# A change to a kernel

A Trainium2 kernel in raw Bass. Each change is traced through the code before it is run; then its result is given, and at the end why.

## The inputs

From the reference program:

~~~python
D_MODEL = 1024
BATCH = 1
SEQ = 512
DEPTH = 2
GRID_W = 64
CTX_LEN = 256
N_AB = (DEPTH + 1) // 2
N_C = DEPTH // 2
A_HEADS = 8
A_KV_HEADS = 2
A_HEAD_DIM = 64
A_WIDTH = A_HEADS * A_HEAD_DIM
A_KV_WIDTH = A_KV_HEADS * A_HEAD_DIM
WINDOW = 128
Q_BLOCK = WINDOW
ROPE_BASE = 10000.0
B_WIDTH = D_MODEL // 2
CONV_W = 3
AB_IN_WIDTH = 2 * A_WIDTH + 2 * A_KV_WIDTH + 4 * B_WIDTH
AB_OUT_WIDTH = A_WIDTH + B_WIDTH
C_HEADS = 8
C_KEY_DIM = 128
C_VAL_DIM = D_MODEL // C_HEADS
C_F_WIDTH = C_HEADS * C_KEY_DIM
C_I_WIDTH = C_HEADS * C_VAL_DIM
C_IN_WIDTH = 3 * C_F_WIDTH + 2 * C_I_WIDTH
CHUNK = 32
DEEPNORM_ALPHA = (2 * DEPTH) ** 0.25
DEEPNORM_BETA = (8 * DEPTH) ** -0.25
LN_EPS = 1e-5
RMS_EPS = 1e-6
HEAD_DIM = 64
N_ATTN_HEADS = 8
N_KV_GROUPS = 2
GQA_RATIO = N_ATTN_HEADS // N_KV_GROUPS
ATTN_WIDTH = N_ATTN_HEADS * HEAD_DIM
N_MLP_GROUPS = 8
MLP_WIDTH = N_MLP_GROUPS * HEAD_DIM
MIX_WIDTH = ATTN_WIDTH + MLP_WIDTH
KV_WIDTH = N_KV_GROUPS * HEAD_DIM
N_BRANCH = 3
def setup_inputs(seed=0):
    out = dict(first_inputs(seed))
    for name, value in second_inputs(seed + 1).items():
        if name != "x":
            out[name + "_2"] = value
    return out
def setup_inputs(seed=0):
    import zlib
    import numpy as np
    out = dict(_drawn_inputs(seed))
    spreads = {}
    factors = {'ctx': 4.593,
     'sink_ab': 64.0,
     'gnorm_c': 8.0,
     'cmp_b1_2': 3.194,
     'gmlp_ln_g_2': 4.847,
     'gmlp_ln_b_2': 24.143,
     'conv_b_2': 2.672,
     'ple_norm_g_2': 7.341,
     'cmp_b2_2': 2.941}
    for name, (base, spread) in spreads.items():
        noise = np.random.default_rng([zlib.crc32(name.encode()), seed]).standard_normal(out[name].shape)
        drawn = base * np.exp(spread * noise) if base else spread * noise
        out[name] = __import__('jax').numpy.asarray(drawn.astype(out[name].dtype))
    for name, factor in factors.items():
        out[name] = (out[name] * factor).astype(out[name].dtype)
    return out
~~~

## The kernel

This version passes the check below. Parts that the changes do not touch are left out, as marked.

~~~python
import numpy as np
from contextlib import ExitStack
import concourse.bass as bass
from concourse import mybir
P = 128
D = 1024
L = 512
LC = 256
T = L + LC
KT = D // P
HD = 64
NH = 8
# ... lines 13 to 16 left out
FF = 2816
FT = FF // P
NCMP = 31
UNIT = 2048
# ... lines 21 to 61 left out
class Sems:
    def __init__(self, nc, es, tag):
# ... lines 64 to 70 left out
        self.pe_tile = sem("pe_tile")
        self.act_out = sem("act_out")
        self.dve_out = sem("dve_out")
# ... lines 74 to 88 left out
        self.weights = sem("weights")
# ... lines 90 to 123 left out
        self.sigmoid = sem("sigmoid")
        self.kept = sem("kept")
        self.joined = sem("joined")
# ... lines 127 to 129 left out
def program(nc, d):
    f32, f32r, bf16 = mybir.dt.float32, mybir.dt.float32r, mybir.dt.bfloat16
    A = mybir.ActivationFunctionType
    O = mybir.AluOpType
    AX = mybir.AxisListType.X
    es = ExitStack()
    with es:
# ... lines 137 to 144 left out
        psb = es.enter_context(nc.psum_tensor("ps", [P, 8 * 512], f32))
        X = xb_[:, :].rearrange("p (k t) -> p k t", k=KT)
        PS = psb[:, :].rearrange("p (b n) -> p b n", b=8)
# ... lines 148 to 268 left out
        def stage_start():
# ... lines 270 to 281 left out
            with nc.Block() as block:
                @block.sync
                def _(sp):
# ... lines 285 to 295 left out
                    for i, ks in enumerate(chunks):
                        sp.dma_start(X[:, ks, 0:L], d["xT"][:, ks, :]).then_inc(x_arrived[i], 16)
                        sp.dma_start(X[:, ks, L:T], d["ctxT"][:, ks, :]).then_inc(x_arrived[i], 16)
# ... lines 299 to 355 left out
                    def link(ins):
                        steps[0] += 1
                        ins.then_inc(S.dve_step, 1)
                        dve.wait_ge(S.dve_step, steps[0])
# ... lines 360 to 458 left out
                    def link(ins):
                        steps[0] += 1
                        ins.then_inc(S.dve_step, 1)
                        dve.wait_ge(S.dve_step, steps[0])
# ... lines 463 to 506 left out
        def stage_ab_attention():
# ... lines 508 to 519 left out
            for n in range(NQ):
                loc = list(range(max(0, n - 1), min(NB - 1, n + 1) + 1)) if n < NB else []
                for rp in range(2):
                    G = 2 * n + rp
# ... lines 524 to 532 left out
            def region(u):
                G, part, cs, ks = units[u]
# ... lines 535 to 544 left out
            with nc.Block() as block:
# ... lines 546 to 549 left out
                def _(pe):
                    def scores(u):
                        G, part, cs, ks = units[u]
# ... lines 553 to 572 left out
                    def flip(u):
                        G, part, cs, ks = units[u]
# ... lines 575 to 582 left out
                    def mix(u):
                        G, part, cs, ks = units[u]
# ... lines 585 to 613 left out
                def _(act):
                    def exps(u):
                        G, part, cs, ks = units[u]
# ... lines 617 to 628 left out
                    def joint(G):
                        act.wait_ge(S.decays, G + 1)
                        nc.scalar.activation(parts(joint_w, G), parts(joint_w, G), A.Exp).then_inc(S.weights, 1)
                    def copy(u):
                        G, part, cs, ks = units[u]
# ... lines 634 to 659 left out
                def _(dve):
                    steps = [0]
                    def link(ins):
                        steps[0] += 1
                        ins.then_inc(S.dve_step, 1)
                        dve.wait_ge(S.dve_step, steps[0])
                    def shift(u):
                        G, part, cs, ks = units[u]
# ... lines 668 to 685 left out
                    def coefficients(G):
                        dve.wait_ge(S.probs, last_of[G] + 1)
                        dve.wait_ge(S.weights, G + 1)
# ... lines 689 to 695 left out
                    def norm(u):
                        G, part, cs, ks = units[u]
# ... lines 698 to 704 left out
                    def out(u):
                        G, part, cs, ks = units[u]
# ... lines 707 to 728 left out
        def stage_mid():
# ... lines 730 to 739 left out
            rstd, padded_, picks_ = c(T), c(KT * 32), c(2)
# ... lines 741 to 750 left out
            with nc.Block() as block:
                @block.sync
                def _(sp):
# ... lines 754 to 757 left out
                    def weights(n):
# ... lines 759 to 811 left out
                def _(pe):
# ... lines 813 to 845 left out
                    def mean(who):
                        if who:
                            pe.wait_ge(S.joined, 1)
# ... lines 849 to 952 left out
                def _(dve):
                    steps = [0]
                    def link(ins):
                        steps[0] += 1
                        ins.then_inc(S.dve_step, 1)
                        dve.wait_ge(S.dve_step, steps[0])
                    def join(i):
                        who, k = i // KT, i % KT
                        dve.wait_ge(S.pe_tile, i + 1)
                        x = X[:, k, spans[who]]
                        nc.vector.scalar_tensor_tensor(x, bank(i), modv(0, 2, who, k), x, O.mult, O.add)\
                            .then_inc(S.dve_out, 1)
# ... lines 965 to 978 left out
                    def norm(who, k):
                        x = X[:, k, spans[who]]
                        nc.vector.tensor_tensor(x, x, rstd[:, spans[who]], O.mult).then_inc(S.normed, 1)
# ... lines 982 to 1028 left out
                    nc.vector.tensor_tensor(total[:, 0:LC], total[:, 0:LC], X[:, 7, L:T], O.add).then_inc(S.joined, 1)
# ... lines 1030 to 1050 left out
        def stage_out1():
# ... lines 1052 to 1055 left out
            with nc.Block() as block:
# ... lines 1057 to 1085 left out
                def _(dve):
                    tiles_in.on_dve(dve)
                    for i in range(KT):
# ... lines 1089 to 1092 left out
                        nc.vector.scalar_tensor_tensor(X[:, i, 0:L], PS[:, 2 * (i % 4), :], modv(1, 2, 0, i),
                                                       X[:, i, 0:L], O.mult, O.add).then_inc(S.dve_out, 1)
        def stage_layer_norm(l, W, sq, tmp, start=None):
# ... lines 1096 to 1099 left out
            with nc.Block() as block:
# ... lines 1101 to 1119 left out
                def _(act):
                    for k in range(KT):
                        act.wait_ge(S.dve_out, k + 1)
                        nc.scalar.activation(sq[:, k, 0:W], X[:, k, 0:W], A.Square).then_inc(S.squares, 1)
# ... lines 1124 to 1180 left out
        def stage_c():
# ... lines 1182 to 1195 left out
            with nc.Block() as block:
# ... lines 1197 to 1205 left out
                def _(dve):
                    steps = [0]
                    def link(ins):
                        steps[0] += 1
                        ins.then_inc(S.dve_step, 1)
                        dve.wait_ge(S.dve_step, steps[0])
# ... lines 1212 to 1223 left out
                    def decays(t, dr):
# ... lines 1225 to 1227 left out
                        if t:
                            dve.wait_ge(S.keys, u - 1)
                            dve.wait_ge(S.weights, u - 1)
# ... lines 1231 to 1263 left out
                    def keys(h):
                        for lev in range(LEV):
# ... lines 1266 to 1273 left out
                            last = nc.vector.tensor_tensor(yr, br[:, :, 0:1].to_broadcast([P, n, B]), kr, O.subtract)
                        last.then_inc(S.levels_y, 1)
                    def states(h):
                        if h:
                            dve.wait_ge(S.chunk_out, NB * h)
                        dve.wait_ge(S.weights, 2 * h + 2)
# ... lines 1280 to 1293 left out
                    def weigh(h):
# ... lines 1295 to 1303 left out
                        nc.vector.tensor_tensor(zv_, zv_, q.unsqueeze(1).to_broadcast([P, LEV, L]), O.mult)\
                            .then_inc(S.levelled, 1)
                    def masks(h, n):
# ... lines 1307 to 1317 left out
                        nc.vector.copy_predicated(am[i % 2].rearrange("p (b c) -> p b c", b=4),
                                                  block_mask.bitcast(mybir.dt.uint32).rearrange("p (b c) -> p b c", b=4),
                                                  near_sum.unsqueeze(1).to_broadcast([P, 4, 32])).then_inc(S.summed, 1)
                    def scale(h):
# ... lines 1322 to 1324 left out
                        nc.vector.tensor_tensor(scaled_o.rearrange("p (n c) -> p n c", n=NB),
                                                PS[:, 7, :].rearrange("p (n c) -> p n c", n=NB),
                                                ssq[:, 2, h, :].unsqueeze(2).to_broadcast([P, NB, P]), O.mult)\
# ... lines 1328 to 1354 left out
                def _(act):
                    steps = [0]
                    def link(ins):
                        steps[0] += 1
                        ins.then_inc(S.act_step, 1)
                        act.wait_ge(S.act_step, steps[0])
# ... lines 1361 to 1398 left out
                    def decay_weights(h):
                        if h:
                            act.wait_ge(S.chunk_out, NB * h)
                        for dr in range(2):
                            act.wait_ge(S.exponents, 2 * h + dr + 1)
                            nc.scalar.activation(buf_eb[dr], buf_b[dr][:, 0:L], A.Exp).then_inc(S.weights, 1)
# ... lines 1405 to 1454 left out
                def _(pe):
# ... lines 1456 to 1479 left out
                    def flip_keys(h):
# ... lines 1481 to 1484 left out
                        for dr in range(2):
                            pe.wait_ge(S.state_keys, 2 * h + dr + 1)
                            for i, a in enumerate([L, L + P] + [b * P for b in order(dr)[0:2]]):
# ... lines 1488 to 1597 left out
        rstd = c(2 * L).rearrange("p (g t) -> p g t", g=2)
        cg = c(NCG)
        fbuf_at = c.at
        fbuf = c(KT * L).rearrange("p (k t) -> p k t", k=KT)
# ... lines 1602 to 1624 left out
        hid = c(FT * L).rearrange("p (j t) -> p j t", j=FT)
# ... lines 1626 to 1696 left out
        def layer2(layer):
            layer_now[0] = layer
            base = NU2 * layer
            xt = [X[:, k, 0:L] for k in range(KT)]
            def stage_front():
# ... lines 1702 to 1717 left out
                rms = rstd[:, 0, :]
                jobs = [("kvc", "D"), ("q0", "D"), ("q1", "D"), ("ksw", "D"), ("rot_q0", "D"), ("zv0", "A"),
# ... lines 1720 to 1722 left out
                at = {name: i for i, (name, _) in enumerate(jobs)}
# ... lines 1724 to 1730 left out
                def emptied(name):
                    who = jobs[at[name]][1]
                    return who, sum(w == who for _, w in jobs[:at[name] + 1])
                def both(v):
                    return v.unsqueeze(1).to_broadcast([P, 2, L])
                with nc.Block() as block:
# ... lines 1737 to 1754 left out
                    def _(pe):
                        def begin(name):
                            i = at[name]
                            if i >= 3:
                                who, n = emptied(jobs[i - 3][0])
# ... lines 1760 to 1799 left out
                        def rotate(name, tiles, n):
                            begin(name)
                            for s, x in enumerate(tiles):
# ... lines 1803 to 1897 left out
                        for n in range(NB):
                            m = constb("cmp")[:, n * 32:(n + 1) * 32].unsqueeze(1).to_broadcast([P, 8, 32])
# ... lines 1900 to 1904 left out
                        pe.wait_ge(S.weights, 1)
# ... lines 1906 to 1911 left out
                    def _(act):
# ... lines 1913 to 1917 left out
                        def finished(name):
                            act.wait_ge(S.pe_tile, at[name] + 1)
# ... lines 1920 to 1924 left out
                        for k in range(KT):
                            if k % 2 == 0:
                                nc.scalar.activation(squares_of[:, k:k + 2, :], X[:, k:k + 2, 0:L], A.Square)\
# ... lines 1928 to 1939 left out
                        for b in range(2):
                            finished(f"zv{b}")
# ... lines 1942 to 1950 left out
                        finished("gate")
# ... lines 1952 to 1958 left out
                        finished("fold")
# ... lines 1960 to 1964 left out
                        for i in range(NB):
                            last = nc.scalar.activation(gates[:, i, :], pair("fold")[:, 1, 24 * i:24 * i + 24],
                                                        A.Sigmoid, scale=rtok[:, i:i + 1])
# ... lines 1968 to 1976 left out
                        nc.scalar.activation(ef, ef, A.Exp).then_inc(S.weights, 1)
                        finished("vt")
# ... lines 1979 to 1982 left out
                        finished("turn")
# ... lines 1984 to 1986 left out
                    def _(dve):
                        steps = [0]
                        def link(ins):
                            steps[0] += 1
                            ins.then_inc(S.dve_step, 1)
                            dve.wait_ge(S.dve_step, steps[0])
                        def low(n):
                            stream2.split_low(dve, base + n)
                        def finished(name):
                            dve.wait_ge(S.pe_tile, at[name] + 1)
                        def scaled(name, dst):
                            finished(name)
                            nc.vector.tensor_tensor(dst, pair(name), both(rms), O.mult).then_inc(S.dve_out, 1)
                        def turn_by(name, x, cos, sin):
                            finished(name)
# ... lines 2002 to 2017 left out
                        nc.vector.tensor_tensor(wsT, wsT, const2("tri").unsqueeze(1).to_broadcast([P, NH, P]), O.mult)
# ... lines 2019 to 2026 left out
                        for a in range(2):
                            for g in range(2):
                                src = kvc[:, g, 16 * a:16 * a + 16 * NCMP].rearrange("p (n b) -> p b n", b=16)
                                last = nc.vector.tensor_tensor(
                                    blk4[:, 16 * a:16 * a + 16, g, 0:NCMP], src,
                                    pe_[:, 16 * a:16 * a + 16].unsqueeze(2).to_broadcast([P, 16, NCMP]), O.add)
# ... lines 2033 to 2063 left out
                        link(nc.vector.tensor_tensor(zv, zv, row("ln_g").unsqueeze(1).to_broadcast([P, NB, L]), O.mult))
# ... lines 2065 to 2069 left out
                        finished("w2")
                        dve.wait_ge(S.ready, 3)
                        for r in range(4):
                            rs = slice(32 * r, 32 * r + 32)
                            last = nc.vector.tensor_tensor(
                                vblk[rs, :, r * HD:(r + 1) * HD],
                                pair("w2")[rs, 1, 0:P].rearrange("p (g e) -> p g e", g=2),
                                row("b2v")[rs, :].unsqueeze(1).to_broadcast([32, 2, HD]), O.add)
                        last.then_inc(S.dve_out, 1)
                        finished("rot_c")
                        nc.vector.tensor_tensor(tmp[:, 0, 0:64], pair("rot_c")[:, 0, 0:64], const2("sinc"), O.mult)
                        link(nc.vector.tensor_tensor(kcT, kcT, const2("cosc"), O.mult))
                        for g in range(2):
                            hs, ks = slice(HD * g, HD * g + HD), slice(32 * g, 32 * g + 32)
                            last = nc.vector.tensor_tensor(kcB[hs, ks], kcT[hs, ks], tmp[hs, 0, ks], O.add)
                        last.then_inc(S.dve_out, 1)
                        def mlp(b):
                            name = f"mlp{b}"
                            finished(name)
                            js = slice(2 * b, 2 * b + 2)
                            bias = row("bs").rearrange("p (j t) -> p j t", j=NT4)
                            for j in (2 * b, 2 * b + 1):
                                last = nc.vector.tensor_tensor(
                                    vm[:, j, :].rearrange("p (c t) -> p c t", c=NB),
                                    pair(name)[:, j % 2, :].rearrange("p (c t) -> p c t", c=NB),
                                    bias[:, j, :].unsqueeze(1).to_broadcast([P, NB, P]), O.add)
# ... lines 2096 to 2101 left out
                        finished("cmp")
# ... lines 2103 to 2106 left out
                        nc.vector.scalar_tensor_tensor(ex, sc, ASCALE, st[:, 1, :].unsqueeze(2).to_broadcast([P, 32, 32]),
                                                       O.mult, O.add).then_inc(S.dve_out, 1)
                        dve.wait_ge(S.weights, 1)
# ... lines 2110 to 2116 left out
                        nc.vector.tensor_tensor(ex, ex, st[:, 3, :].unsqueeze(2).to_broadcast([P, 32, 32]), O.mult)\
                            .then_inc(S.probs, 1)
            def stage_attention():
# ... lines 2120 to 2139 left out
                with nc.Block() as block:
# ... lines 2141 to 2156 left out
                    def _(pe):
                        def scores(u):
# ... lines 2159 to 2162 left out
                            for c_, (r, s) in enumerate(combos):
# ... lines 2164 to 2166 left out
                            for g in range(2):
                                last = nc.tensor.matmul(
                                    r_[:, g, :].rearrange("p (c t) -> p c t", c=nc_)[:, :, n * P:w], constb("ident"),
                                    constb("up").unsqueeze(1).to_broadcast([P, nc_, P]), start=False, stop=True)
# ... lines 2171 to 2181 left out
                        def mix(u):
                            n, combos, nc_, w = shape(u)
                            pe.wait_ge(S.copied, 2 * u + 2)
                            for c_, (r, s) in enumerate(combos):
# ... lines 2186 to 2254 left out
                        def link(ins):
                            steps[0] += 1
                            ins.then_inc(S.dve_step, 1)
                            dve.wait_ge(S.dve_step, steps[0])
# ... lines 2259 to 2307 left out
            def stage_tail():
                S, N = stage_sems()
                u_wo, u_up, u_dn, u_p = [base + U2[n] for n in ("wo", "up", "down", "pleg")]
# ... lines 2311 to 2313 left out
                pT = hid[:, 8:10, :]
                pp = hid[:, 10:18, :]
                hs = fbuf[:, 0:4, :].rearrange("p (b s) t -> p b s t", b=2)
                hc = fbuf[:, 4:8, :].rearrange("p (b s) t -> p b s t", b=2)
                chunks = [range(0, 8), range(8, 16), range(16, FT)]
                res_gain = {"wo": "post_mix", "dn": "post_ffn"}
# ... lines 2320 to 2326 stand in the diff
                sum_bank = {"attn": 4, "mlp": 5, "wo0": 0, "wo1": 1, "up0": 2, "up1": 3, "dn0": 2, "dn1": 2, "ple": 3}
                pooled = {"attn": 0, "mlp": 0, "wo0": 3, "wo1": 5, "up0": 8, "up1": 11, "dn0": 14, "dn1": 16, "ple": 22}
# ... lines 2329 to 2334 stand in the diff
                    return PS[:, b, :].rearrange("p (h t) -> p h t", h=2)
                def half_bank(s, m):
                    return two(2 + 2 * s + m)
                def wo_banks(m, s=None):
                    if s is None:
                        return tile2(4 * m), tile2(4 * m + 2)
                    return two(4 * s + 2 * (m - 2)), two(4 * s + 2 * (m - 2) + 1)
                with nc.Block() as block:
                    @block.sync
                    def _(sp):
                        sp.sem_clear(N.range)
                        if layer == 0:
                            loads = small_loads(sp, S, 1)
                        stream2.load(sp, base + 16, u_dn + 8)
# ... lines 2349 to 2355 stand in the diff
                        if layer == 0:
                            sp.wait_ge(S.load, loads)
                    @block.gpsimd
                    def _(pool):
                        done = [0]
                        def add(k, ts):
# ... lines 2362 to 2384 left out
                    def _(pe):
                        def tile(u, h, out, ts, ks, first=True, last=True, ready=None, free=False):
                            wh, wl = [x.rearrange("p (k n) -> p k n", k=KT) for x in (high(u), low(u))]
                            hs_ = slice(h * P, (h + 1) * P)
                            for k in ks:
                                if ready is not None:
                                    pe.wait_ge(S.operand, ready + k % KT + 1)
                                ins = product3(out, wh[:, k % KT, hs_], wl[:, k % KT, hs_], ah[k % KT][:, ts],
                                               al[k % KT][:, ts], first and k == ks[0], last and k == ks[-1])
                                if free and k < ks[-1]:
# ... lines 2395 to 2403 left out
                        def project_out(u):
                            def unit(m, h, s=None):
                                ts = slice(0, L) if s is None else halves[s]
                                for i, bank in enumerate(wo_banks(m, s)):
# ... lines 2408 to 2415 left out
                            for s in range(2):
                                for m in (2, 3):
                                    stream2.ready(pe, u + m)
                                    pe.wait_ge(S.joined, s + 1)
# ... lines 2420 to 2423 left out
                        def project_down_end(u):
                            ks = chunks[2]
                            ready = SPLIT_DN + 16
                            for m in range(2):
                                stream2.ready(pe, u + m)
                                for h in range(2):
                                    last = tile(u + m, h, PS[:, 2 * m + h, :], slice(0, L), ks, False, True,
                                                ready if m + h == 0 else None)
                                last.then_inc(S.pe_tile, 1)
                            for s in range(2):
                                for m in (2, 3):
# ... lines 2435 to 2437 left out
                                    for h in range(2):
                                        last = tile(u + m, h, half_bank(s, m)[:, h, :], halves[s], ks)
# ... lines 2440 to 2445 left out
                        for s in range(2):
                            for j in range(2):
                                stream2.ready(pe, u_up + j)
                                if s == 0:
                                    pe.wait_ge(S.joined, 5 + j)
                                for h in range(2):
                                    last = tile(u_up + j, h, PS[:, PAIR[j] + h, halves[s]], halves[s], range(KT),
# ... lines 2453 to 2458 left out
                        for j in range(2, FT):
# ... lines 2460 to 2466 left out
                            for h in range(2):
                                last = tile(u_up + j, h, PS[:, PAIR[j % 4] + h, :], slice(0, L), range(KT),
                                            free=(j == FT - 1 and h == 1))
# ... lines 2470 to 2476 left out
                                for h in range(2):
                                    last = tile(u, h, PS[:, 2 * m + h, :], slice(0, L), chunks[v], v == 0, v == 1 and m >= 2,
                                                SPLIT_DN + KT * v if m + h == 0 else None, m == 3 and h == 1)
                                last.then_inc(S.pe_tile, 1)
                        project_down_end(u_dn + 8)
                        w = raw(u_p).rearrange("p (k n) -> p k n", k=2)
                        stream2.arrived(pe, u_p)
                        pe.wait_ge(S.load2, 16)
                        for j in range(KT):
                            if j >= 6:
                                pe.wait_ge(S.kept, j - 5)
                            for k in range(2):
# ... lines 2489 to 2495 stand in the diff
                            stream2.ready(pe, u_g + m)
                            if m < 3:
                                pe.wait_ge(S.kept, (4, 6, 8)[m])
                            if m == 3:
                                pe.wait_ge(S.res_root, sum_no["ple"])
# ... lines 2501 to 2507 stand in the diff
                    def _(act):
                        evicts = [0]
                        def finished(name):
                            act.wait_ge(S.pe_tile, job_no[name])
                        def split(n, name):
                            if name:
                                finished(name)
                            stream2.split_high(act, n)
                        def copy(m, ts, bank):
                            evicts[0] += 1
                            nc.scalar.activation(fbuf[:, 2 * m:2 * m + 2, ts], bank, A.Copy).then_inc(S.act_out, 1)
                        def square(m, ts):
                            nc.scalar.activation(sq[:, 2 * m:2 * m + 2, ts], fbuf[:, 2 * m:2 * m + 2, ts], A.Square)\
                                .then_inc(S.squares, 1)
                        def empty(name, m):
                            finished(name)
                            copy(m, slice(0, L), tile2(2 * m))
                            act.wait_ge(S.act_out, evicts[0])
                            square(m, slice(0, L))
                        def joined(n, m, s=None):
                            act.wait_ge(S.joined, n)
                            square(m, slice(0, L) if s is None else halves[s])
                        def root(name, g, ts, n=D):
                            act.wait_ge(S.sums, sum_no[name])
                            nc.scalar.activation(rstd[:, g, ts], PS[:, sum_bank[name], ts], A.Sqrt,
                                                 bias=const("eps")[:, 1:2], scale=1.0 / n).then_inc(S.res_root, 1)
                        def operand(name, s, k):
                            act.wait_ge(S.res_next, (2 * KT if name == "dn" else 0) + KT * s + k + 1)
                            nc.scalar.activation(ah[k][:, halves[s]], X[:, k, halves[s]], A.Copy,
                                                 scale=vec2(next_gain[name], k)).then_inc(S.rms_high, 1)
                        def next_squares(s):
                            for k in range(0, KT, 2):
                                nc.scalar.activation(sq[:, k:k + 2, halves[s]], X[:, k:k + 2, halves[s]], A.Square)\
                                    .then_inc(S.res_squares, 1)
                        def chunk(v):
                            act.wait_ge(S.ready, chunks[v][-1] + 1)
                            for k in chunks[v]:
                                if k % KT < KT - 1:
                                    act.wait_ge(S.mixed, 7 * v + k % KT + 1)
                                else:
                                    finished(("up21", "dn3", "dn7")[v])
                                nc.scalar.activation(ah[k % KT], hid[:, k, :], A.Copy).then_inc(S.rms_high, 1)
                        split(u_wo + 1, None)
                        for i, name in enumerate(("attn", "mlp")):
                            root(name, i, slice(0, L), L)
                        split(u_wo + 2, "wo0")
                        joined(1, 0)
                        split(u_wo + 3, "wo1")
                        joined(2, 1)
                        joined(3, 2, 0)
                        joined(4, 3, 0)
                        root("wo0", 0, halves[0])
                        for k in range(2):
                            operand("wo", 0, k)
                        split(u_up, "wo2B")
                        joined(5, 2, 1)
                        for k in range(2, KT):
                            operand("wo", 0, k)
                        joined(6, 3, 1)
                        split(u_up + 1, "wo3B")
                        next_squares(0)
                        root("wo1", 0, halves[1])
                        for k in range(KT):
                            operand("wo", 1, k)
                        next_squares(1)
# ... lines 2573 to 2575 left out
                        for j in range(FT):
                            if j == FT - 1:
                                chunk(0)
                            if j:
                                split(u_up + j + 2, jobs[up_done[j] - 1])
# ... lines 2581 to 2591 left out
                        for i in range(1, 8):
                            split(u_dn + i + 1, f"dn{i - 1}")
# ... lines 2594 to 2596 left out
                        for m in (2, 3):
                            copy(m, slice(0, L), tile2(2 * m))
# ... lines 2599 to 2602 left out
                        joined(7, 2, 0)
                        joined(8, 3, 0)
                        root("dn0", 0, halves[0])
                        for k in range(2):
                            operand("dn", 0, k)
                        split(u_g, "dn10B")
                        joined(9, 2, 1)
                        for k in range(2, KT):
                            operand("dn", 0, k)
                        joined(10, 3, 1)
                        def keep(j):
                            finished(f"p{j}")
                            nc.scalar.activation(pp[:, j, :], PS[:, P_BANK[j], :], A.Copy).then_inc(S.kept, 1)
# ... lines 2616 to 2636 stand in the diff
                        def link(ins):
                            steps[0] += 1
                            ins.then_inc(S.dve_step, 1)
                            dve.wait_ge(S.dve_step, steps[0])
                        def finished(name):
                            dve.wait_ge(S.pe_tile, job_no[name])
                        def inverse(name, g, ts):
                            dve.wait_ge(S.res_root, sum_no[name])
                            nc.vector.reciprocal(rstd[:, g, ts], rstd[:, g, ts]).then_inc(S.rms_root, 1)
                            dve.wait_ge(S.rms_root, sum_no[name])
                        def result(name, s, k):
                            if k == 0:
                                inverse(f"{name}{s}", 0, halves[s])
                            nc.vector.scalar_tensor_tensor(fbuf[:, k, halves[s]], fbuf[:, k, halves[s]],
                                                           vec2(res_gain[name], k), rstd[:, 0, halves[s]], O.mult, O.mult)\
                                .then_inc(S.res_scaled, 1)
                        def add(name, s, k):
                            dve.wait_ge(S.res_scaled, (2 * KT if name == "dn" else 0) + KT * s + k + 1)
                            x = X[:, k, halves[s]]
                            nc.vector.tensor_tensor(x, x, fbuf[:, k, halves[s]], O.add).then_inc(S.res_next, 1)
                        def operand(name, s, k):
                            first = SPLIT_UP if name == "wo" else SPLIT_G
                            dve.wait_ge(S.rms_high, first + KT * s + k + 1)
                            nc.vector.scalar_tensor_tensor(al[k][:, halves[s]], X[:, k, halves[s]],
                                                           vec2(next_gain[name], k), ah[k][:, halves[s]].bitcast(f32),
                                                           O.mult, O.subtract).then_inc(S.operand, 1)
                        def join(m, s):
                            finished(f"dn{8 + m}{'AB'[s]}")
                            v = fbuf[:, 2 * m:2 * m + 2, halves[s]]
                            nc.vector.tensor_tensor(v, v, half_bank(s, m), O.add).then_inc(S.joined, 1)
                        def meet(name, m, s=None):
                            finished(name)
                            ts = slice(0, L) if s is None else halves[s]
                            v, w = fbuf[:, 2 * m:2 * m + 2, ts], sq[:, 2 * m:2 * m + 2, ts]
                            for i, (out, bank) in enumerate(zip((v, w), wo_banks(m, s))):
                                r = rstd[:, i, ts]
                                last = nc.vector.tensor_tensor(out, bank, r.unsqueeze(1).to_broadcast([P, 2, r.shape[1]]),
                                                               O.mult)
                            link(last)
                            nc.vector.tensor_tensor(v, v, w, O.add).then_inc(S.joined, 1)
                        def half(name, s, weights):
                            for k in range(KT + 2):
# ... lines 2679 to 2681 left out
                                    add(name, s, k - 1)
                                if k >= 2:
                                    operand(name, s, k - 2)
                                if k == 3 and weights:
                                    split_low(dve, weights)
                                    if name == "dn":
                                        join(2, 1)
                                    else:
                                        meet("wo2B", 2, 1)
                                if k == 7 and weights:
                                    if name == "dn":
                                        join(3, 1)
                                    else:
                                        meet("wo3B", 3, 1)
                        def chunk(v):
                            for k in chunks[v]:
                                dve.wait_ge(S.rms_high, SPLIT_DN + k + 1)
                                nc.vector.tensor_tensor(al[k % KT], hid[:, k, :], ah[k % KT].bitcast(f32), O.subtract)\
                                    .then_inc(S.operand, 1)
                        split_low(dve, u_wo + 1)
                        inverse("attn", 0, slice(0, L))
                        inverse("mlp", 1, slice(0, L))
                        meet("wo0", 0)
                        split_low(dve, u_wo + 2)
                        split_low(dve, u_wo + 3)
                        meet("wo1", 1)
                        meet("wo2A", 2, 0)
                        meet("wo3A", 3, 0)
                        half("wo", 0, u_up)
                        split_low(dve, u_up + 1)
                        half("wo", 1, None)
                        split_low(dve, u_up + 2)
                        def scaled(j):
# ... lines 2715 to 2718 left out
                            nc.vector.tensor_tensor(hs[:, j % 2, :, :], tile2(PAIR[j % 4]),
                                                    rstd[:, 1, :].unsqueeze(1).to_broadcast([P, 2, L]), O.mult)\
# ... lines 2721 to 2725 left out
                        for j in range(FT):
                            if j == FT - 1:
# ... lines 2728 to 2732 left out
                            if 0 < j < FT - 1:
# ... lines 2734 to 2744 left out
                        gated(FT - 1)
# ... lines 2746 to 2748 left out
                                chunk(i // 4 + 1)
                        for m in range(9, 12):
                            split_low(dve, u_dn + m)
                        dve.wait_ge(S.act_out, 2)
                        join(2, 0)
                        join(3, 0)
# ... lines 2755 to 2773 stand in the diff
        stage_layer_norm(1, L, sq, fbuf[:, 0, :], first_loads)
        for layer in range(2):
            layer2(layer)
        S, N = stage_sems()
        with nc.Block() as block:
            @block.sync
            def _(sp):
                sp.dma_start(d["out"], X[:, :, 0:L]).then_inc(S.store, 16)
                sp.wait_ge(S.store, 16)
HEAD_COLUMNS = np.concatenate([np.arange(HD) + HD * h for t in range(NT4) for h in (t, t + 4)])
# ... lines 2784 to 2854 left out
def layout(i):
# ... lines 2856 to 2869 left out
    wo = f["w_out_ab"][0]
    ab_out = np.concatenate([wo[0:512][HEAD_COLUMNS], wo[512:]], axis=0)
# ... lines 2872 to 2880 left out
    for l in range(2):
        g = {k[:-2]: v[l] for k, v in f.items() if k.endswith("_2")}
        w = g["w_in"]
        q, kc, vc, ks, vs, kw, vw, zg, zu, zv = np.split(
            w, np.cumsum([512, 128, 128, 128, 128, 128, 128, 24, 512]), axis=1)
        win = np.concatenate([q[:, HEAD_COLUMNS], kc[:, :64], vc[:, :64], kc[:, 64:], vc[:, 64:], ks, kw, vs, vw,
                              zu, zv], axis=1)
        c1 = g["cmp_w1"].reshape(2, 4, 8, HD, 256).transpose(1, 0, 3, 2, 4).reshape(4, P, UNIT)
        wo = np.concatenate([g["w_o"][0:512][HEAD_COLUMNS], g["w_o"][512:]], axis=0)
        up = g["w_up"].reshape(D, 2, FT, P).transpose(0, 2, 1, 3).reshape(D, -1)
        dn = np.concatenate([g["w_down"], np.zeros((24 * P - FF, D), np.float32)])
        dn = dn.reshape(3, 8, P, 4, 256).transpose(0, 3, 2, 1, 4).reshape(12, P, UNIT)
        pj = ktiles(g["w_ple_proj"]).reshape(1, P, UNIT)
        seg.append(np.concatenate([units_of(win), c1, units_of(wo), units_of(up), dn, units_of(g["w_ple_gate"]), pj]))
        a = np.zeros((P, NV2), np.float32)
        for name, x in [("pre_mix", vec(g["pre_mix_g"])), ("b1", vec(g["cmp_b1"].reshape(-1))),
# ... lines 2897 to 2900 left out
                        ("cw", g["conv_w"].reshape(3, 2, FT, P).transpose(3, 2, 1, 0).reshape(P, -1)),
                        ("cb", g["conv_b"].reshape(2, FT, P).transpose(2, 1, 0).reshape(P, -1)),
# ... lines 2903 to 2933 left out
~~~

## The check

Each version is built for the chip and then run in the instruction-level simulator with its race detector on. The run must end, and the outputs must be finite and agree with the reference within bounds. A version can fail by a data race, a semaphore race, a deadlock, NaN or inf, wrong values, a read of memory that it has not written, or a refusal by the build. The simulator fills memory that was never written with NaN and refuses most reads of bytes that still belong to an earlier tile.

## Change 1, to the kernel above

~~~diff
--- before.py
+++ after.py
@@ -2320,7 +2320,7 @@
                 next_gain = {"wo": "pre_ffn", "dn": "ple_g"}
                 jobs = ["wo0", "wo1", "wo2A", "wo3A", "wo2B", "wo3B", "up0A", "up1A", "up0B", "up1B"]
                 jobs += [f"up{j}" for j in range(2, FT)] + [f"dn{i}" for i in range(10)]
-                jobs += ["dn10A", "dn11A", "dn10B", "dn11B"] + [f"p{j}" for j in range(KT)] + [f"g{m}" for m in range(4)]
+                jobs += ["dn10A", "dn11A", "dn10B", "dn11B"] + [f"p{j}" for j in range(KT)] + [f"g{m}" for m in range(3)] + ["g3a", "g3b"]
                 job_no = {name: i + 1 for i, name in enumerate(jobs)}
                 up_done = [job_no[f"up{j}B" if j < 2 else f"up{j}"] for j in range(FT)]
                 sum_no = {"attn": 1, "mlp": 2, "wo0": 3, "wo1": 4, "up0": 5, "up1": 6, "dn0": 7, "dn1": 8, "ple": 9}
@@ -2329,6 +2329,7 @@
                 PAIR = [4, 6, 0, 2]
                 P_BANK = [0, 1, 4, 5, 6, 7, 0, 1]
                 SPLIT_UP, SPLIT_DN, SPLIT_G = 0, 2 * KT, 2 * KT + FT
+                gate_parts = [(m, slice(2 * m, 2 * m + 2)) for m in range(3)] + [(3, slice(6, 7)), (3, slice(7, 8))]
                 def tile2(b):
                     return PS[:, b:b + 2, :]
                 def two(b):
@@ -2349,7 +2350,7 @@
                         sp.wait_ge(S.operand, SPLIT_DN + 16)
                         sp.dma_start(pT, d["pT"][layer, :, :].rearrange("p (k t) -> p k t", k=2)).then_inc(S.load2, 16)
                         stream2.load(sp, u_dn + 8, u_g + 1)
-                        sp.wait_ge(S.kept, KT)
+                        sp.wait_ge(S.pe_tile, job_no["p7"])
                         stream2.fetch(sp, u_g + 1)
                         stream2.load(sp, u_g + 2, u_g + 6)
                         sp.wait_ge(S.load2, 16)
@@ -2489,7 +2490,7 @@
                                 last = nc.tensor.matmul(PS[:, P_BANK[j], :], w[:, k, j * P:(j + 1) * P], pT[:, k, :],
                                                         start=(k == 0), stop=(k == 1))
                             last.then_inc(S.pe_tile, 1)
-                            if j == 3:
+                            if j == 5:
                                 pe.wait_ge(S.res_root, sum_no["dn0"])
                                 sums("dn1", halves[1], sq)
                         for m in range(4):
@@ -2501,7 +2502,8 @@
                             for h in range(2):
                                 last = tile(u_g + m, h, PS[:, PAIR[m] + h, :], slice(0, L), range(KT),
                                             ready=SPLIT_G + KT if m + h == 0 else None)
-                            last.then_inc(S.pe_tile, 1)
+                                if m == 3 or h == 1:
+                                    last.then_inc(S.pe_tile, 1)
                             if m == 0:
                                 sums("ple", slice(0, L), sq)
                     @block.scalar
@@ -2616,21 +2618,20 @@
                         act.wait_ge(S.operand, SPLIT_G)
                         for j in range(4):
                             keep(j)
+                        next_squares(0)
                         root("dn1", 0, halves[1])
                         for k in range(KT):
                             if k + 4 < KT:
                                 keep(k + 4)
                             operand("dn", 1, k)
+                        next_squares(1)
                         split(u_g + 1, "dn11B")
-                        next_squares(0)
-                        next_squares(1)
                         root("ple", 1, slice(0, L))
-                        for m in range(4):
+                        for i, (m, ks) in enumerate(gate_parts):
                             if m < 3:
                                 split(u_g + m + 2, f"g{m}")
-                            act.wait_ge(S.dve_out, FT + m + 1)
-                            nc.scalar.activation(fbuf[:, 2 * m:2 * m + 2, :], fbuf[:, 2 * m:2 * m + 2, :], A.Sigmoid)\
-                                .then_inc(S.sigmoid, 1)
+                            act.wait_ge(S.dve_out, FT + i + 1)
+                            nc.scalar.activation(fbuf[:, ks, :], fbuf[:, ks, :], A.Sigmoid).then_inc(S.sigmoid, 1)
                     @block.vector
                     def _(dve):
                         steps = [0]
@@ -2755,19 +2756,20 @@
                         half("dn", 0, u_g)
                         half("dn", 1, None)
                         split_low(dve, u_g + 1)
-                        for m in range(4):
-                            finished(f"g{m}")
+                        for i, (m, ks) in enumerate(gate_parts):
+                            finished(jobs[job_no["g0"] - 1 + i])
                             if m == 0:
                                 inverse("ple", 1, slice(0, L))
-                            pg = fbuf[:, 2 * m:2 * m + 2, :]
-                            nc.vector.tensor_tensor(pg, tile2(PAIR[m]),
-                                                    rstd[:, 1, :].unsqueeze(1).to_broadcast([P, 2, L]), O.mult)\
+                            pg, n = fbuf[:, ks, :], ks.stop - ks.start
+                            b = PAIR[m] + ks.start - 2 * m
+                            nc.vector.tensor_tensor(pg, PS[:, b:b + n, :],
+                                                    rstd[:, 1, :].unsqueeze(1).to_broadcast([P, n, L]), O.mult)\
                                 .then_inc(S.dve_out, 1)
                             if m < 3:
                                 split_low(dve, u_g + m + 2)
-                            dve.wait_ge(S.sigmoid, m + 1)
-                            link(nc.vector.tensor_tensor(pg, pg, pp[:, 2 * m:2 * m + 2, :], O.mult))
-                            nc.vector.tensor_tensor(X[:, 2 * m:2 * m + 2, 0:L], X[:, 2 * m:2 * m + 2, 0:L], pg, O.add)
+                            dve.wait_ge(S.sigmoid, i + 1)
+                            link(nc.vector.tensor_tensor(pg, pg, pp[:, ks, :], O.mult))
+                            nc.vector.tensor_tensor(X[:, ks, 0:L], X[:, ks, 0:L], pg, O.add)
             stage_front()
             stage_attention()
             stage_tail()
~~~

### Trace

1. Hunks in order.
 - `jobs`: `g3` becomes `g3a`, `g3b`, which alters `pe_tile` numbers.
 - `gate_parts`: five parts, k slices 0:2, 2:4, 4:6, 6:7, 7:8.
 - sync: the fetch of `u_g + 1` waits for `pe_tile` at `p7` instead of `kept` 8.
 - PE: the `res_root` wait and `sums("dn1", ...)` (bank 2) move from after p3 to after p5.
 - PE: gate tile 3 increments `pe_tile` once per h.
 - ACT: `next_squares(0)` moves before `root("dn1")`, and `next_squares(1)` before the split. The sigmoids run over five parts.
 - DVE: the gate loop runs over five parts (banks, `dve_out`, `sigmoid`, `pp`, `X`).

2. Do the job numbers agree? There are 10 wo/up jobs, 20 up jobs (j 2..21) and 10 dn jobs, 40 in all. Then come 4 half jobs (41..44), p0..p7 = 45..52, g0..g2 = 53..55, g3a = 56, g3b = 57. PE increments once for each of g0..g2 (`h == 1`) and twice for m = 3, reaching 57. `jobs[job_no["g0"] - 1 + i]` gives g0, g1, g2, g3a, g3b for i = 0..4. The ACT splits ask for `g0`, `g1`, `g2` only, so no name is missing.

3. Gate loop by hand.
 - i = 0: b = 4, n = 2.
 - i = 2: PAIR 0, b = 0 + 4 - 4 = 0, n = 2.
 - i = 3: ks 6:7, b = 2 + 6 - 6 = 2, n = 1.
 - i = 4: b = 3, n = 1.
 The broadcast [P, n, L] matches `fbuf[:, ks, :]`. DVE reads bank 2 while PE writes bank 3 for h = 1, which are different banks. Bank 3 also held the ple sum, and PE waits for `res_root` of ple before m = 3. `dve_out` reaches FT + 5 and ACT waits for FT + i + 1. `sigmoid` reaches 5. The `link` separates the multiply from the final add.

4. Sync hunk. Formerly all eight keeps gated the fetch; now p7's matmuls do. The weights `w = raw(u_p)` are last read by p7, and its increment is on the matmul itself. The Trainium skill (PSUM page) says that engine-attached updates fire on completion, and the tensor page says matmuls complete in program order. So the reads of `w` are over. Which slot the fetch fills is in left-out lines.

5. ACT order. `next_squares(0)` rewrites `sq` half 0. Its last earlier reader is `sums("dn0")`, which ACT passed at `root("dn0")` through `S.sums`. `sums("dn1")` reads `halves[1]` only. X half 0 is complete: `operand("dn", 0, k)` waited for `res_next` up to 2·KT + 8. `next_squares(1)` overwrites `sq` half 1 after `root("dn1")`, so sum dn1 is complete, and after the eighth `operand("dn", 1, 7)`, so X is final. The `res_squares` increments keep their order. These moves hold.

6. PE move. Which waits stand before p4 and p5? The loop is: `if j >= 6: pe.wait_ge(S.kept, j - 5)`, then two matmuls into `PS[:, P_BANK[j], :]`. P_BANK = [0, 1, 4, 5, 6, 7, 0, 1]. So p4 writes bank 6 and p5 bank 7, with no wait of their own. What last lived there? `half_bank(s, m)` is `two(2 + 2 * s + m)`: (0,2) is bank 4, (0,3) bank 5, (1,2) bank 6, (1,3) bank 7. So dn10B is in bank 6 and dn11B in bank 7.

7. Who reads banks 6 and 7? DVE `join(2, 1)` and `join(3, 1)`: `tensor_tensor(v, v, half_bank(s, m), O.add)`, which raise `joined` to 9 and 10. In `half("dn", 0, u_g)` they stand at k == 3 and k == 7. That half begins with `inverse("dn0", ...)`, which waits for `res_root` of dn0 = 7. This in turn needs ACT's `root("dn0")`, which needs the PE's dn0 sum. So both reads come strictly after the dn0 sum.

8. What ordered p4 behind them before? After p3, PE ran `sums("dn1", halves[1], sq)`. ACT makes the squares of half 1 for tiles 2 and 3 in `joined(9, 2, 1)` and `joined(10, 3, 1)`, each behind a wait on `joined`. A sum over those squares must wait for them, hence for both joins. With the sum at j == 3, p4 and p5 came after the reads of banks 6 and 7. With it at j == 5, they come before it.

9. Does another wait stand in? `stream2.arrived(pe, u_p)` concerns weight arrival, and `load2` 16 concerns pT, whose DMA is issued after `operand` SPLIT_DN + 16. Neither mentions the joins. The `res_root` dn0 wait moved too, and it would not cover the joins anyway. The `kept` waits begin at j = 6, and ACT's `keep(0)` comes after `joined(10, 3, 1)`, so p6 would be covered, but not p4 or p5. Banks 4 and 5 for p2 and p3 need joins 7 and 8, which the dn0 sum covers if it stands in the left-out end of `project_down_end`. A wait on `joined` 10 there is not visible; it would make PE stall before p0.

10. Timing. After the dn0 sum, PE needs the rest of dn10B, dn11B and p0..p3 (eight matmuls) before p4 writes bank 6. DVE meanwhile needs the root, a reciprocal, several scaled results, adds and operands, and a `split_low`, before `join(2, 1)`. So p4 probably lands first and `fbuf` gets p4's product instead of dn10B, besides the unordered write and read. By the PSUM page, PE writes and DVE reads on one bank also need a semaphore.

11. Deadlock? p4 and p5 need nothing, so nothing blocks. `sums("dn1")` needs joins that DVE reaches after root dn0. `root("dn1")` follows keep(3), which needs p3. keep(4..7) follow root dn1; p6 and p7 need kept 1 and 2, already given. The run does not stop.

12. Weighing. The gate split, the sync wait and the squares hold. The one fault is the lost order between `join(2, 1)`, `join(3, 1)` and p4, p5 on banks 6 and 7. Wrong values would follow, but the race detector should meet the unordered accesses first. The forecast is a data race, with a left-out wait in `project_down_end` as the only escape.

Verdict before the run: it fails with a data race (chance of passing: 7 in 100).

### Result

The version failed with a data race.

~~~text
PsumBankConflict: PSUM bank conflict (core 0): DVE READ(ps) and the earlier PE WRITE(ps) both use PSUM bank 6, partitions 0-31, and nothing orders them: the earlier instruction is PE instruction #8926 and engine DVE is only synchronized with PE instructions through #8880.
Prior Instruction I-14417 :  PE Matmult out=[dt.float32@ps_set+3072:[[4096, 128], [1, 512]]] in=[dt.float32@arena2_set+13248:[[23019, 128], [1, 512]], dt.float32@raw_ring_set+3584:[[4096, 128], [1, 128]]] start_tensor_calc=False stop_tensor_calc=True tile_size=(128, 128) tile_position=(0, 0)  update:S[pe_tile_a]++1
Current Instruction I-15593 : DVE TensorTensor wait:S[pe_tile_a]>=43 out=[dt.float32@arena2_set+6848:[[23019, 128], [512, 2], [1, 256]]] in=[dt.float32@arena2_set+6848:[[23019, 128], [512, 2], [1, 256]], dt.float32@ps_set+3072:[[4096, 128], [1, 512]]] op=AluOpType.add  update:S[joined_a]++1
~~~

## Trying a fix

Steps 6 to 8 found this. The DVE line's `pe_tile` 43 is dn10B, so it is `join(2, 1)`; the PE write at ps+3072, bank 6, is p4. Each write needs its join: `joined` 9 before p4, and 10 before p5 on bank 7. The sum can stay at j == 5.

~~~diff
--- before.py
+++ after.py
@@ -2487,4 +2487,6 @@
                             if j >= 6:
                                 pe.wait_ge(S.kept, j - 5)
+                            if j in (4, 5):
+                                pe.wait_ge(S.joined, j + 5)
                             for k in range(2):
                                 last = nc.tensor.matmul(PS[:, P_BANK[j], :], w[:, k, j * P:(j + 1) * P], pT[:, k, :],
~~~

The waits put p4 after `join(2, 1)` and p5 after `join(3, 1)`. Those joins need the dn0 root and earlier work, not p4 or p5, so no cycle appears. The counts are six meets, then joins 7 to 10. What remains is a fault the first one hid, in the earlier squares or the earlier fetch, since the helpers behind both are left out. A pass is likely. Chance of passing: 82 in 100.

The patched version passed the check.

The pass confirms that two waits on `joined`, 9 before p4 and 10 before p5, order the writes after the joins; the patched version was not run on a chip. This cures the fault and adds no more order than those two banks need. It gives up running p4 and p5 ahead of the joins, and keeps the sum at `j == 5`. The squares and the fetch passed only together with the rest, so no run proves them alone.

## Why change 1 failed

The deciding rule is in the message and on the PSUM page of the Trainium skill: accesses by two engines to one bank and quadrant need an order between them, which a semaphore has to give.

Before the change the dn1 sum stood ahead of p4. It needs all the half-1 squares, and ACT makes those of tiles 2 and 3 only after `joined` 9 and 10, so it held back p4 and p5 too.

A chip is harmed too: p4 can overwrite dn10B before it is added, and an overlap in time raises `PSUM_COLLISION`.

The trace in hindsight. The trace's forecast of a data race was right. Steps 6, 7 and 8 decided it, and they hold.

Step 8 rested on the left-out body of `sums`. Steps 9 and 12 left open a hidden wait in `project_down_end`; the message settles that nothing ordered this pair. Step 10's guess that p4 lands first is borne out in the simulator, where p4 is the prior instruction.

The bank 7 pair, p5 against `join(3, 1)`, is not named in the message. By the printed lines it had the same gap, and the patched version closes both. Step 4's slot question stays with left-out lines; the patched version passed with that fetch in place.

To carry over. When a sum or other wait-bearing call moves later past matmuls on the PE queue, list each PSUM bank that those matmuls write and check that the last access to it by another engine is still ordered before them by some remaining wait.
